# A change to a kernel

A Trainium2 kernel in raw Bass. Each change is traced through the code before it is run; then its result is given, and at the end why.

## The inputs

From the reference program:

~~~python
D_MODEL = 1024
BATCH = 1
SEQ = 512
DEPTH = 2
N_MIXERS = 2
EPS = 1e-6
POOL_WINDOWS = (2, 4, 8, 16)
N_POOL_GROUPS = len(POOL_WINDOWS)
POOL_GROUP_DIM = D_MODEL // N_POOL_GROUPS
HEAD_DIM = 64
N_HEADS = D_MODEL // HEAD_DIM
D_ATTN = N_HEADS * HEAD_DIM
ATTN_PATTERNS = ((128, 1), (512, 4), (2048, 16))
N_ATTN_GROUPS = len(ATTN_PATTERNS)
HEAD_GROUPS = tuple(N_HEADS // N_ATTN_GROUPS + (1 if g < N_HEADS % N_ATTN_GROUPS else 0) for g in range(N_ATTN_GROUPS))
ROPE_THETA = 10000.0
D_FF = -(-8 * D_MODEL // (3 * 256)) * 256
N_POOL_LAYERS = (DEPTH + 1) // 2
N_ATTN_LAYERS = DEPTH // 2
NEG_INF = -1e30
MIX_WIDTH = D_MODEL
SGU_CHUNK = 128
SGU_WIDTH = MIX_WIDTH // 2
SGU_GROUPS = 4
SGU_GROUP_DIM = SGU_WIDTH // SGU_GROUPS
ATT_WIDTH = MIX_WIDTH - SGU_WIDTH
ATT_HEAD_DIM = 64
ATT_HEADS = ATT_WIDTH // ATT_HEAD_DIM
IDX_HEADS = 4
IDX_HEAD_DIM = 64
TOPK_MAX = 256
ROPE_THETA_2 = 500000.0
ROPE_FRACTION = 4
D_FF_2 = 2816
Q_BLOCK = 128
RMS_EPS = 1e-6
def setup_inputs(seed=0):
    out = dict(first_inputs(seed))
    for name, value in second_inputs(seed + 1).items():
        if name != "x":
            out[name + "_2"] = value
    return out
def setup_inputs(seed=0):
    import zlib
    import numpy as np
    out = dict(_drawn_inputs(seed))
    spreads = {}
    factors = {'ada_b_2': 3.999,
     'norm_ffn1_2': 8.0,
     'norm_mix_2': 6.584,
     'sgu_b_2': 8.0,
     'norm_ffn2_2': 8.0,
     'final_norm_2': 2.73}
    for name, (base, spread) in spreads.items():
        noise = np.random.default_rng([zlib.crc32(name.encode()), seed]).standard_normal(out[name].shape)
        drawn = base * np.exp(spread * noise) if base else spread * noise
        out[name] = __import__('jax').numpy.asarray(drawn.astype(out[name].dtype))
    for name, factor in factors.items():
        out[name] = (out[name] * factor).astype(out[name].dtype)
    return out
~~~

## The kernel

This version passes the check below. Parts that the changes do not touch are left out, as marked.

~~~python
from contextlib import ExitStack
import numpy as np
import concourse.bass as bass
from concourse import mybir
P = 128
S = 512
D = 1024
KC = D // P
NB = S // P
DFF = 2816
NF = DFF // P
HD = 64
# ... lines 13 to 15 left out
SLAB = 1024
# ... lines 17 to 21 left out
FR = mybir.dt.float32r
# ... lines 23 to 91 left out
def program(nc, x, norm_mix, norm_ffn, norm_final, pool_w_in, pool_w_group, pool_scale, pool_w_out,
# ... lines 93 to 95 left out
    with ExitStack() as ctx:
# ... lines 97 to 152 left out
        w_hi_more = place("w_hi_more", [P, 2, SLAB], FR, at=ada_at)
        w_lo_more = place("w_lo_more", [P, 2, SLAB], FR, at=ada_at + 2 * SLAB * 4)
# ... lines 155 to 210 left out
        bank = [ctx.enter_context(nc.psum_tensor(f"bank{i}", [P, S], F32)) for i in range(8)]
# ... lines 212 to 221 left out
        s_used = sem("slab_used_by_pe")
# ... lines 223 to 295 left out
        s_sumT = sem("head_sums_turned")
        s_sumA = sem("head_sums_in_token_order")
        s_sumB = sem("head_sums_back")
        s_even = sem("even_chunk_of_a_slab_done")
        s_part = sem("first_part_added_to_x")
        s_ratio = sem("second_mean_over_first_variance")
        s_first = sem("first_half_of_x_turned")
        s_second = sem("second_half_of_x_turned")
        s_gain = sem("final_gain_loaded")
        s_wgt = sem("first_half_of_x_gained")
        s_ssq = sem("token_sum_of_squares_by_act")
        s_ynat2 = sem("y_first_half_scaled_by_act")
        s_t = sem("weight_block_sum_ready")
        s_evac = sem("product_copied_by_act")
        s_comb = sem("products_added")
        s_sil = sem("gate_activated")
        s_mul = sem("gate_times_up_ready")
        s_ssum = sem("h_block_sum_ready")
        s_shi = sem("h_block_sum_hi_ready")
        s_slo = sem("h_block_sum_lo_ready")
        def kview(w):
            return w.rearrange("(k p) c -> p k c", p=P)
        def pairs_of(w, col0, n_pairs):
            v = kview(w)
            return [v[:, 4 * half:4 * half + 4, col0 + 256 * j:col0 + 256 * j + 256]
                    for j in range(n_pairs) for half in range(2)]
        def down_slabs(w):
            v = kview(w)
            return [v[:, 2 * kk:2 * kk + 2, 512 * half:512 * half + 512] for half in range(2) for kk in range(NF // 2)]
        ROTATED = ("q", "k", "iq", "ik")
        A1_GROUPS = [(2, [(kind, 2 * j), (kind, 2 * j + 1)]) for kind in ("q", "k", "v") for j in range(4)]
        A2_GROUPS = [(2, [("iq", 0), ("iq", 1)]), (1, [("ik", 0)])]
        for kind in ("q", "k", "va", "u", "v"):
            A2_GROUPS += [(2, [(kind, 2 * j), (kind, 2 * j + 1)]) for j in range(2)]
        wg = pool_w_group[0].rearrange("g (k p) e -> p (g k) e", p=P)
        n_slabs, n_loads = 0, 0
        N0, R0 = {}, {}
        for name, n in [("pool_in", 8), ("group", 2), ("pool_out", 8), ("ffn0", 66), ("proj0", 24), ("out0", 8),
                        ("ffn1", 66), ("ffn2", 66), ("proj1", 23), ("out1", 8), ("ffn3", 66), ("ffn4", 66),
                        ("proj2", 23), ("out2", 8), ("ffn5", 66)]:
            N0[name], R0[name] = n_slabs, n_loads
            n_slabs += n + (30 if name in [f"ffn{f}" for f in BLOCKED] else 0)
            n_loads += n
        def load_of(n):
            return n - 30 * sum(n >= N0[f"ffn{f}"] + 74 for f in BLOCKED)
        def slab_of(r):
            return r + 30 * sum(r >= R0[f"ffn{f}"] + 44 for f in BLOCKED)
        def raw_slab(n):
            return raw[:, load_of(n) % RAW, :]
        PRODUCT_LOAD = {0: 0, 3: 2, 5: 3}
        PRODUCT_SUM = {1: 1, 2: 2, 4: 3, 6: 4}
# ... lines 347 to 356 stand in the diff
        up_of = [ffn_w_up[0], ffn_w_up[1]] + [None] * 4
        down_of = [ffn_w_down[0], ffn_w_down[1], ffn1_w_out_2[0], ffn2_w_out_2[0], ffn1_w_out_2[1], ffn2_w_out_2[1]]
        for f, w in ((2, ffn1_w_in_2[0]), (3, ffn2_w_in_2[0]), (4, ffn1_w_in_2[1]), (5, ffn2_w_in_2[1])):
            gate_of[f], up_of[f] = w[:, 0:DFF], w[:, DFF:2 * DFF]
        H0 = {name: 8 * i for i, name in enumerate(
            ["n0", "n1", "n2", "attn0", "n3", "n5", "n6", "attn1", "n7", "n8", "n9", "attn2", "n10"])}
        KEPT = [{2: "n5", 3: "n7", 4: "n8", 5: "n10"}[f] for f in BLOCKED]
        HT0 = {name: 8 * i for i, name in enumerate(["n5", "n6", "n7", "n8", "n9", "n10"])}
        SCALED_AFTER = {0: "n0", 1: "n1", 2: "n2", 3: "n3"}
        GAIN_ROW = {0: VEC_ROWS["norm_mix"], 1: VEC_ROWS["norm_ffn"], 2: VEC_ROWS["norm_mix"] + KC, 3: VEC_ROWS["norm_ffn"] + KC}
        X_BANKS = (2, 3, 4, 6)
        def nth(q):
            return q + 1 if q < 4 else q
        def sq_count(q, k):
            return 24 + 2 * k + q - 3 if q in (4, 5) else 8 * (q - 1) + k + 1
        def sum_count(q, k):
            return 7 * (q - 1) + k if q < 4 else (21 + 2 * (k - 1) + q - 3 if q < 6 else 6 * q - 3 + k)
        OT0 = [0, 8, 12]
        SPREAD_BANKS = (6, 7, 4, 5)
        ON0 = [0, 9, 17]
        OUT_BANK = {"pool_out": 4, "out0": 0, "out1": 0, "out2": 0}
        STEP_BANKS = (0, 1, 6, 7)
        MIX_BANKS = (0, 1, 6)
        TILE_U = 15
        SGU_AT = {20: (0, 1), 22: (2, 3)}
        ROUNDS = {12: 1, 13: 1, 14: 2, 15: 3, 16: 3, 17: 2, 18: 2, 19: 2}
        LAST_ROUNDS = {20: 1, 21: 5, 22: 2}
        MIX_ROUNDS = range(0, 8)
        assert sum(ROUNDS.values()) == TOPK // 8 == sum(LAST_ROUNDS.values()) + len(MIX_ROUNDS)
        V0 = [0, 8, 12]
        ACT0 = {"pool": 0} | {f: 8 + NF * f for f in range(6)}
        A0 = []
        for pair_at in range(0, HEAD_GROUPS[0][1], 2):
            for h in (pair_at, pair_at + 1):
                A0.append((h, 0, [(4 * h, 0, 0, 0, P, 0), (4 * h + 1, P, 0, P, 2 * P, P)]))
            for h in (pair_at, pair_at + 1):
                A0.append((h, 3, [(4 * h + 2, 2 * P, P, 0, 2 * P, P), (4 * h + 3, 3 * P, 2 * P, 2 * P, 2 * P, P)]))
        for g in (1, 2):
            for h in range(*HEAD_GROUPS[g]):
                A0.append((h, 0, [(4 * h + r, r * P, r * P, r * P, P, (2 + g) * P) for r in range(4)]))
        LAST_STEP = {h: s for s, (h, _, _) in enumerate(A0)}
        DONE_AT = {s: h for h, s in LAST_STEP.items()}
        V_EARLY = 6
        V_STEP = {12: 6, 15: 7}
        DILATED = HEAD_GROUPS[0][1]
        O_VECTOR = (6, 8, 10, 12)
        ATT = [dict(nh=16, u0=0, h0=0, nu=len(A0), b=a1), dict(nh=8, u0=len(A0), h0=16 - len(O_VECTOR), p0=16, nu=32, b=a2),
               dict(nh=8, u0=len(A0) + 32, h0=24 - len(O_VECTOR), p0=48, nu=32, b=a2)]
        def o_count(h, by_vector):
            return sum((g in O_VECTOR) == by_vector for g in range(h + 1))
# ... lines 407 to 418 left out
        for name in N0:
# ... lines 420 to 422 left out
            elif name.startswith("ffn") and int(name[3:]) not in BLOCKED:
# ... lines 424 to 427 left out
        FILL, at = {}, 2
# ... lines 429 to 448 left out
        def _(sp):
            def load(r, src, i=0, shape=None, wait=True):
                if r >= RAW and wait:
                    last = r - RAW
                    f = next((f for f in BLOCKED if 4 <= last - R0[f"ffn{f}"] < 44), None)
                    if f is None:
                        sp.wait_ge(s_lo, slab_of(last) + 1 + 4 * i)
                    else:
                        blocks_free(f, (last - R0[f"ffn{f}"]) % 4, (last - R0[f"ffn{f}"]) // 4 - 1)
                dst = raw[:, r % RAW, :].rearrange("p (k c) -> p k c", c=shape)
                return sp.dma_start(dst, src).then_inc(s_load[r % RAW], 16)
            def blocks_free(f, x, b):
                if x in (0, 3):
                    sp.wait_ge(s_lo, N0[f"ffn{f}"] + 4 + (1 if x == 0 else 6) + 7 * b)
# ... lines 463 to 471 left out
            def load_ffn(f):
                nb = R0[f"ffn{f}"]
# ... lines 474 to 537 left out
        def _(pool):
# ... lines 539 to 550 left out
            def mix_tables(m):
                pool.wait_ge(s_used, N0[f"proj{m}"])
# ... lines 553 to 566 left out
            def positions(m):
                pool.wait_ge(s_adastep, 8 * N_MOD * (m + 2))
                if 2 * m in BLOCKED:
                    pool.wait_ge(s_used, N0[f"ffn{2 * m}"] + 74)
                pool.dma_start(side["ang"][:, 3, :].bitcast(I32), positions_2[0:1, :].to_broadcast([P, S])).then_inc(s_pos, 16)
            def project_lo(m):
                nb = N0[f"proj{m}"]
# ... lines 574 to 603 left out
        def _(act):
# ... lines 605 to 609 left out
            def split_hi(nb, i=0):
                if nb >= n_slabs:
                    return
                r = load_of(nb)
                act.wait_ge(s_load[r % RAW], 16 * (r // RAW + 1) + 16 * i)
                for m in (1, 2):
                    if nb == N0[f"proj{m}"] + 2:
                        act.wait_ge(s_ik2, 32 * m)
                if nb >= SPL:
                    act.wait_ge(s_used, nb - SPL + 1 + 4 * i)
                nc.scalar.activation(w_hi[:, nb % SPL, :], raw_slab(nb), ACT.Copy).then_inc(s_hi, 1)
# ... lines 621 to 655 left out
            def silu_table():
                nc.scalar.activation(scratch1[:], small[:, 65:66], ACT.Silu)
            def norm_tail(q, hname, shift):
                if q == 5:
                    act.wait_ge(s_ratio, 1)
                    nc.scalar.activation(sd4[:, 0, :], sd4[:, 3, :], ACT.Sqrt, bias=small[:, 65:66])
                    nc.scalar.activation(sd4[:, 2, :], sd4[:, 1, :], ACT.Sqrt).then_inc(s_sd, 1)
                else:
                    act.wait_ge(s_mean, nth(q) - 1)
                    nc.scalar.activation(sd4[:, 0, :], bank[7][:, 0:NB], ACT.Sqrt, bias=small[:, 65:66]).then_inc(s_sd, 1)
                if shift is not None and shift % 72 != 24:
                    silu_table()
                base = H0[hname]
                for k in range(KC):
                    act.wait_ge(s_htmp, HT0[hname] + k + 1)
                    src = h_f[:, k, :] if hname in KEPT else work[:, k % 4, :]
                    if shift is None:
                        nc.scalar.activation(h_hi[:, k, :], src, ACT.Copy).then_inc(s_hhi, 1)
                    else:
                        if k == 0:
                            act.wait_ge(s_mod, 18 if shift < 72 else 36)
                        nc.scalar.activation(h_hi[:, k, :], src, ACT.Identity,
                                             bias=mod[:, shift + k:shift + k + 1]).then_inc(s_hhi, 1)
            def residual_squares(q, ks):
                for k in ks:
                    square_chunk(q, k)
                    if q == 4:
                        square_chunk(5, k)
                    if q in SCALED_AFTER:
                        gained_hi(q, k)
            def act_his(f, kk):
                m = N0[f"ffn{f}"] + 4 + 63
                act.wait_ge(s_mul, 22 * order(f) + 2 * kk + 2)
                if kk < 3:
                    act.wait_ge(s_lo, m + (1, 4, 6)[kk] + 1)
                else:
                    for c in (2 * kk, 2 * kk + 1):
                        act.wait_ge(s_used, m + (1, 2, 4, 5)[(c - 6) // 4] + 1)
                for c in (2 * kk, 2 * kk + 1):
                    nc.scalar.activation(act_hi[:, c, :], act_f[:, c, :], ACT.Copy).then_inc(s_ahi, 1)
            def blocked_ffn(f):
                n, r, o = N0[f"ffn{f}"], R0[f"ffn{f}"], order(f)
                shift = {2: 0, 3: 48, 4: 72, 5: 120}[f]
                l, which = shift // 72, shift % 72 // 48
                def product_hi(p, j, i):
                    m = n + 4 + 7 * p + j
                    if j in PRODUCT_LOAD:
                        x = r + 4 + 4 * p + PRODUCT_LOAD[j]
                        act.wait_ge(s_load[x % RAW], 16 * (x // RAW + 1) + 32 * i)
                        src = raw[:, x % RAW, :]
# ... lines 706 to 713 stand in the diff
                def sum_hi(x):
                    act.wait_ge(s_ssum, 4 * o + x + 1)
                    if x > 1:
                        nc.scalar.activation(s_tile[:, x, 0], sum_f[:, x], ACT.Copy).then_inc(s_shi, 1)
                        return
                    for k in range(4):
                        add = shift_sums[:, l, which, k:k + 1] if x == 0 else mod[:, shift + 4 + k:shift + 5 + k]
                        nc.scalar.activation(s_tile[:, x, 0, k, :], sum_f[:, x, k, :], ACT.Identity, bias=add).then_inc(s_shi, 1)
                def body(p, i, last=False):
                    m, e, muls = n + 4 + 7 * p, 30 * o + 3 * p, 22 * o + 2 * (p + 1)
                    one = bank[(1 + p) % 2]
                    act.wait_ge(s_used, m + 1 + 14 * i)
                    act.wait_ge(s_mul, muls - 1 + 4 * i)
                    nc.scalar.activation(work[:, 0, :], one[:], ACT.Copy).then_inc(s_evac, 1)
                    product_hi(p, 3, i)
                    if last:
                        act_his(f, 0)
                    act.wait_ge(s_used, m + 2 + 14 * i)
                    act.wait_ge(s_mul, muls + 4 * i)
                    nc.scalar.activation(work[:, 1, :], bank[2][:], ACT.Copy).then_inc(s_evac, 1)
                    product_hi(p, 4, i)
                    act.wait_ge(s_used, m + 3 + 14 * i)
                    nc.scalar.activation(work[:, 2, :], one[:], ACT.Copy).then_inc(s_evac, 1)
                    product_hi(p, 5, i)
                    product_hi(p, 6, i)
                    act.wait_ge(s_comb, e + 1 + 6 * i)
                    nc.scalar.activation(work[:, 0, :], work[:, 0, :], ACT.Silu).then_inc(s_sil, 1)
                    if last:
                        act_his(f, 1)
                        split_hi(n + 74)
                        act_his(f, 2)
                        split_hi(n + 75)
                    else:
                        product_hi(p + 1, 0, i)
                        product_hi(p + 1, 1, i)
                    act.wait_ge(s_used, m + 7 + 14 * i)
                    nc.scalar.activation(work[:, 3, :], one[:], ACT.Silu).then_inc(s_sil, 1)
# ... lines 751 to 767 stand in the diff
                body(0, 4)
                body(1, 4, True)
            def ffn(f, q_next):
                nb, at, dt, aa = N0[f"ffn{f}"], AT0[f"ffn{f}"], DT0[f"ffn{f}"], ACT0[f]
                def body(i, first=False):
                    split_hi(nb + 2, i)
                    split_hi(nb + 3, i)
                    if first:
                        deviation(2 * f + 1)
                    for c in range(2):
                        if f < 2:
                            act.wait_ge(s_gate, NF * f + c + 1 + 2 * i)
                            nc.scalar.activation(work[:, c, :], work[:, c, :], ACT.Silu).then_inc(s_actT, 1)
                        else:
                            act.wait_ge(s_used, nb + 2 + 4 * i)
                            nc.scalar.activation(work[:, c, :], bank[c][:], ACT.Silu).then_inc(s_actT, 1)
                    split_hi(nb + 4, i)
                    split_hi(nb + 5, i)
                    for c in range(2):
                        act.wait_ge(s_dveT, dt + c + 1 + 2 * i)
                        nc.scalar.activation(act_hi[:, bass.ds(i * 2 + c, 1), :], work[:, 2 + c:3 + c, :], ACT.Copy).then_inc(s_ahi, 1)
                if f in BLOCKED:
                    blocked_ffn(f)
                    nb += 30
                else:
                    if f < 2:
                        body(0, True)
                    with act.Fori(1 if f < 2 else 0, NF // 2) as i:
                        body(i)
                for s in range(22):
                    if f in BLOCKED and s + 3 < NF // 2:
                        act_his(f, s + 3)
                    if s < 21:
                        split_hi(nb + 44 + s + 2)
                    if f in (2, 4) and s in (17, 19):
                        j = (s - 17) // 2
                        act.wait_ge(s_tab, f - 2 + j + 1)
                        nc.scalar.activation(side["cos"][:, j, :], side["cos"][:, j, :], ACT.Sin).then_inc(s_sin, 1)
                    if 12 <= s < 16 and q_next is not None:
                        residual_squares(q_next, (s - 12,))
                if q_next is None:
                    return
                if q_next not in SCALED_AFTER:
                    root_table()
                residual_squares(q_next, (4, 5, 6))
                split_hi(nb + 67)
                residual_squares(q_next, (7,))
            def out_phase(name, q_next):
                nb = N0[name]
                for j in range(4):
                    split_hi(nb + 2 * j + 2)
                    split_hi(nb + 2 * j + 3)
                    residual_squares(q_next, (2 * j, 2 * j + 1))
            def out_rest(name, q_next):
                nb = N0[name]
                root_table()
                split_hi(nb + 5)
                for j in range(4):
                    if j < 3:
                        split_hi(nb + 6 + j)
                    residual_squares(q_next, (2 * j,))
                    if j == 3:
                        split_hi(nb + 9)
                    residual_squares(q_next, (2 * j + 1,))
            def project(m, groups, bufs):
                nb, at = N0[f"proj{m}"], AT0[f"proj{m}"]
# ... lines 834 to 843 left out
                for g, (slabs, tiles) in enumerate(groups + [(0, [])]):
# ... lines 845 to 848 left out
                    for j in range(slabs):
# ... lines 850 to 852 left out
                        if slot < 23:
                            split_hi(n + 2 + j)
# ... lines 855 to 867 left out
                    if m == 0 and tiles and tiles[0][0] == "v":
                        for _, idx in tiles:
                            act.wait_ge(s_used, n)
# ... lines 871 to 907 left out
                    for kind, idx in tiles:
                        if m == 0 and kind == "v":
                            continue
                        act.wait_ge(s_used, n)
# ... lines 912 to 926 left out
            def mix(m):
                t = ATT[m]
                u0, b_, nu, nh = t["u0"], a2, t["nu"], t["nh"]
                out = N0[f"out{m}"]
# ... lines 931 to 955 left out
                for u in range(nu):
# ... lines 957 to 966 left out
                    if u == 0:
                        split_hi(out + 1)
                    if u in OUT_SPLIT:
                        split_hi(out + OUT_SPLIT[u])
# ... lines 971 to 978 left out
            def dilated_attention():
# ... lines 980 to 1006 left out
                for s in range(n_steps):
                    if s in V_STEP:
                        split_v(V_STEP[s])
                    if s == 9:
                        split_hi(N0["out0"] + 1)
# ... lines 1012 to 1046 left out
            nb = N0["pool_in"]
            split_hi(nb)
            act.wait_ge(s_setup, 1)
            link(nc.scalar.activation(vec[:], bank[5][:, 0:N_VEC], ACT.Copy))
            for k in range(KC):
                gained_hi(0, k)
                if k == 1:
                    split_hi(nb + 1)
# ... lines 1055 to 1058 left out
            split_hi(nb + 2)
            link(nc.scalar.activation(adab[:], bank[5][:, P:P + 2 * N_MOD * KC], ACT.Copy))
            split_hi(nb + 3)
            nc.scalar.activation(cact[:], vec[:, VEC_ROWS["c"]:VEC_ROWS["c"] + KC], ACT.Silu).then_inc(s_vec, 1)
            for j in range(4):
                if j < 3:
                    split_hi(nb + 4 + 2 * j)
# ... lines 1066 to 1068 left out
                if j < 3:
                    split_hi(nb + 5 + 2 * j)
            nb = N0["group"]
            for j in range(2):
                split_hi(nb + j + 2)
                for c in range(4 - 4 * j, 8 - 4 * j):
                    act.wait_ge(s_used, nb + j + 1)
# ... lines 1076 to 1078 left out
            ffn(0, 2)
# ... lines 1080 to 1082 left out
            ffn(1, 4)
# ... lines 1084 to 1086 left out
            for l in range(2):
                q = 5 + 3 * l
                ffn(2 + 2 * l, q + 1)
# ... lines 1090 to 1094 left out
                ffn(3 + 2 * l, q + 3 if l == 0 else None)
# ... lines 1096 to 1117 left out
        def _(dve):
# ... lines 1119 to 1130 left out
            def add_square(q, k):
# ... lines 1132 to 1140 left out
                V.tensor_tensor(total, total, part, ALU.add).then_inc(s_sum, 1)
                if q == 4:
                    add_square(5, k)
            def rstd_columns(q):
                inv = sd4[:, 1, :]
                if q == 5:
                    first = sd4[:, 3, :]
                    dve.wait_ge(s_mean, nth(q) - 1)
                    link(V.tensor_scalar(first, bank[7][:, 0:NB], EPS, None, ALU.add))
# ... lines 1150 to 1164 left out
            def norm_tail(q, hname, gains, shift=None):
# ... lines 1166 to 1171 left out
                for k in range(KC + 1):
# ... lines 1173 to 1177 left out
                    if k:
# ... lines 1179 to 1181 left out
                        V.scalar_tensor_tensor(out=h_lo[:, c, :], in0=normed(c), scalar=sh,
                                               in1=h_hi[:, c, :].bitcast(F32), op0=ALU.add, op1=ALU.subtract)\
                            .then_inc(s_hlo, 1)
            def residual(c, src, gate):
                V.scalar_tensor_tensor(out=xT[:, c, :], in0=src, scalar=1.0 if gate is None else gate[:, c:c + 1],
                                       in1=xT[:, c, :], op0=ALU.mult, op1=ALU.add).then_inc(s_x, 1)
            def act_los(f, kk):
                for c in (2 * kk, 2 * kk + 1):
                    dve.wait_ge(s_ahi, ACT0[f] + c + 1)
                    V.tensor_tensor(act_lo[:, c, :], act_f[:, c, :], act_hi[:, c, :].bitcast(F32), ALU.subtract).then_inc(s_alo, 1)
            def blocked_ffn(f):
                n, r, o = N0[f"ffn{f}"], R0[f"ffn{f}"], order(f)
                shift = {2: 0, 3: 48, 4: 72, 5: 120}[f]
                l, which = shift // 72, shift % 72 // 48
                def loaded(p, x, i):
                    a = r + 4 + 4 * p + x
                    dve.wait_ge(s_load[a % RAW], 16 * (a // RAW + 1) + 32 * i)
                    return raw[:, a % RAW, :]
                def weight_sum(p, j, i):
                    t = 40 * o + 4 * p + 8 * i
                    if j == 1:
                        low, up = loaded(p, 0, i), loaded(p, 1, i)
                        ins = V.tensor_tensor(t_sum[1][:], up, low, ALU.subtract)
                    elif j == 2:
                        up = loaded(p, 3, i)
                        dve.wait_ge(s_t, t + 1)
                        ins = V.tensor_tensor(t_sum[2][:], up, t_sum[1][:], ALU.subtract)
                    elif j == 4:
                        up, low = loaded(p, 3, i), loaded(p, 1, i)
                        ins = V.tensor_tensor(t_sum[4][:], up, low, ALU.subtract)
                    else:
                        up = loaded(p, 2, i)
                        dve.wait_ge(s_t, t + 2)
                        ins = V.tensor_tensor(t_sum[6][:], up, t_sum[2][:], ALU.subtract)
                    ins.then_inc(s_t, 1)
                def product_lo(p, j, i):
                    dve.wait_ge(s_hi, n + 4 + 7 * p + j + 1 + 14 * i)
                    src = raw[:, (r + 4 + 4 * p + PRODUCT_LOAD[j]) % RAW, :] if j in PRODUCT_LOAD else t_sum[j][:]
                    hi, lo = product_slab(f, j)
                    V.tensor_tensor(lo, src, hi.bitcast(F32), ALU.subtract).then_inc(s_lo, 1)
                def sum_lo(x):
                    if x > 1:
                        dve.wait_ge(s_shi, 10 * o + 8 + x - 1)
                        V.tensor_tensor(s_tile[:, x, 1], sum_f[:, x], s_tile[:, x, 0].bitcast(F32), ALU.subtract).then_inc(s_slo, 1)
                        return
                    for k in range(4):
                        dve.wait_ge(s_shi, 10 * o + 4 * x + k + 1)
                        add = shift_sums[:, l, which, k:k + 1] if x == 0 else mod[:, shift + 4 + k:shift + 5 + k]
                        V.scalar_tensor_tensor(out=s_tile[:, x, 1, k, :], in0=sum_f[:, x, k, :], scalar=add,
                                               in1=s_tile[:, x, 0, k, :].bitcast(F32), op0=ALU.add, op1=ALU.subtract).then_inc(s_slo, 1)
                def body(p, i, last=False):
# ... lines 1233 to 1239 stand in the diff
                    def times(at, other, half):
                        dve.wait_ge(s_sil, sil + half + 1 + 4 * i)
                        dve.wait_ge(s_comb, e + 3 + 6 * i)
                        V.tensor_tensor(act_f[:, bass.ds(i * 4 + 2 * b, 2), 256 * half:256 * half + 256],
                                        work[:, at, :].rearrange("p (c s) -> p c s", c=2),
                                        work[:, other, :].rearrange("p (c s) -> p c s", c=2), ALU.mult).then_inc(s_mul, 1)
                    product_lo(p, 3, i)
                    weight_sum(p, 6, i)
                    product_lo(p, 4, i)
# ... lines 1249 to 1264 stand in the diff
                        split_lo(n + 75)
                    else:
                        product_lo(p + 1, 1, i)
                        weight_sum(p + 1, 2, i)
                        product_lo(p + 1, 2, i)
                        weight_sum(p + 1, 4, i)
                    times(3, 1, 1)
                def block(k0, q0):
                    return h_f[:, k0:k0 + 4, q0:q0 + 256]
                split_lo(n + 2)
                V.tensor_tensor(sum_f[:, 0], block(0, 256), block(4, 256), ALU.add).then_inc(s_ssum, 1)
# ... lines 1276 to 1298 stand in the diff
                body(0, 4)
                body(1, 4, True)
            def ffn(f, q_next, gate):
                nb, at, dt, aa = N0[f"ffn{f}"], AT0[f"ffn{f}"], DT0[f"ffn{f}"], ACT0[f]
                late = 1 if f < 2 else 0
                done = N_MOD * f - late
                def ada_half(i, half):
                    dve.wait_ge(s_adaload[half], 16 * (done + 1) + 16 * i)
                    for j in range(4):
                        k = 4 * half + j
                        if k:
                            dve.wait_ge(s_adastep, 8 * done + k + 8 * i)
                        w = ada_w[:, half, j, :]
                        if k == 0:
                            ins = V.tensor_scalar(ada_acc[:], w, cact[:, 0:1], None, ALU.mult)
                        else:
                            ins = V.scalar_tensor_tensor(out=ada_acc[:], in0=w, scalar=cact[:, k:k + 1], in1=ada_acc[:],
                                                         op0=ALU.mult, op1=ALU.add)
                        ins.then_inc(s_adastep, 1)
                def body(i, ada, first=False):
                    split_lo(nb + 2, i)
                    if ada:
                        ada_half(i, 0)
                    split_lo(nb + 3, i)
                    if first:
                        rstd_columns(2 * f + 1)
                        dve.wait_ge(s_spread, 2 * f + 2)
                        V.tensor_copy(rstd_all[:], bank[6][:]).then_inc(s_wide, 1)
                        dve.wait_ge(s_wide, f + 1)
                    if f < 2:
                        for c in range(2):
                            dve.wait_ge(s_used, nb + 2 + 4 * i)
                            V.tensor_tensor(work[:, c, :], bank[c][:], rstd_all[:], ALU.mult).then_inc(s_gate, 1)
                    if ada:
                        ada_half(i, 1)
                    if ada:
                        dve.wait_ge(s_adastep, 8 * done + 8 + 8 * i)
                        V.transpose(ada_turned[:].rearrange("p b r -> p (b r)"), ada_acc[:]).then_inc(s_adaturn, 1)
                        dve.wait_ge(s_adaturn, done + 1 + i)
                        V.tensor_reduce(ada_cols[:], ada_turned[:], AX_X, ALU.add).then_inc(s_adacols, 1)
                    split_lo(nb + 4, i)
                    split_lo(nb + 5, i)
                    dve.wait_ge(s_alo, aa + 2 * i)
                    if f < 2:
                        for c in range(2):
                            dve.wait_ge(s_used, nb + 4 + 4 * i)
                            V.tensor_tensor(work[:, 2 + c, :], bank[2 + c][:], rstd_all[:], ALU.mult).then_inc(s_up, 1)
                    for c in range(2):
                        dve.wait_ge(s_actT, at + c + 1 + 2 * i)
                        if f < 2:
                            dve.wait_ge(s_up, NF * f + c + 1 + 2 * i)
                            V.tensor_tensor(work[:, 2 + c, :], work[:, 2 + c, :], work[:, c, :], ALU.mult).then_inc(s_dveT, 1)
                        else:
                            dve.wait_ge(s_used, nb + 4 + 4 * i)
# ... lines 1353 to 1357 left out
                    if ada:
                        dve.wait_ge(s_adamm, done + 1 + i)
                        for r in range(4):
                            rows = slice(32 * r, 32 * r + 32)
                            ins = V.tensor_tensor(mod[rows, bass.ds(i * 4 + 4 * done, 4)],
                                                  bank[5][rows, 0:S // 32].rearrange("p (j r) -> p r j", r=4)[:, r, :],
                                                  adab[rows, bass.ds(i * 4 + 4 * done, 4)], ALU.add)
# ... lines 1365 to 1387 left out
                def down_done(half, c):
                    if c < 3:
                        dve.wait_ge(s_down, 6 * f + 3 * half + c + 1)
                    else:
                        dve.wait_ge(s_used, nb + 44 + 11 * (half + 1))
# ... lines 1393 to 1425 left out
            def modulation_gains(l):
                m = 72 * l
                dve.wait_ge(s_mod, 18 * (l + 1))
                for n, (vecname, sc) in enumerate((("f1", 8), ("mix2", 32), ("f2", 56))):
                    r = VEC_ROWS[vecname] + 8 * l
                    ins = V.scalar_tensor_tensor(out=coefs[:, l, n, :], in0=mod[:, m + sc:m + sc + 8], scalar=1.0,
                                                 in1=vec[:, r:r + 8], op0=ALU.add, op1=ALU.mult)
# ... lines 1433 to 1435 left out
                for n, s in enumerate((0, 48)):
                    V.tensor_tensor(shift_sums[:, l, n, :], mod[:, m + s:m + s + 4], mod[:, m + s + 4:m + s + 8], ALU.add)
                V.tensor_scalar(coefs[:, l, 3, :], mod[:, m + 16:m + 24], 0.5, None, ALU.mult)
                link(V.tensor_scalar(coefs[:, l, 4, :], mod[:, m + 64:m + 72], 0.5, None, ALU.mult))
            def out_phase(name, q_next, gate):
                nb, dt = N0[name], DT0[name]
                for j in range(4):
# ... lines 1443 to 1445 left out
                    for c in (2 * j, 2 * j + 1):
                        dve.wait_ge(s_used, nb + 2 * j + 2)
# ... lines 1448 to 1454 left out
            def rope_tables(m, step):
# ... lines 1456 to 1463 left out
                if step % 2:
                    magic = 1.5 * 2.0 ** 23
                    link(V.tensor_scalar(t, ang, 1.0 / (2.0 * np.pi), quarter, ALU.mult, ALU.add))
                    link(V.tensor_scalar(t, t, magic, None, ALU.add))
                    link(V.tensor_scalar(t, t, -magic, None, ALU.add))
                    return
                src = ang
                for part in two_pi_parts():
                    link(V.scalar_tensor_tensor(out=r, in0=t, scalar=-part, in1=src, op0=ALU.mult, op1=ALU.add))
                    src = r
                if quarter:
                    link(V.tensor_scalar(r, r, float(np.pi / 2), None, ALU.add))
                V.tensor_scalar(side["cos"][:, j, :], r, pi, -pi, ALU.min, ALU.max).then_inc(s_tab, 1)
                dve.wait_ge(s_tab, 2 * (m - 1) + j + 1)
            def project(m, groups, bufs):
                nb = N0[f"proj{m}"]
# ... lines 1480 to 1503 left out
                def posts(tiles):
# ... lines 1505 to 1507 left out
                    for kind, idx in tiles:
# ... lines 1509 to 1526 left out
                        V.tensor_tensor(rot, rot, bufs["turned"][:], ALU.add).then_inc(s_rot, 1)
# ... lines 1528 to 1554 left out
                def index_sums(x0):
                    for x in (x0, x0 + 1):
# ... lines 1557 to 1564 left out
                        V.scalar_tensor_tensor(out=w, in0=work[:, x % 2, 0:(b + 1) * P], scalar=bufs["wi"][:, b, h:h + 1],
                                               in1=bufs["causal"][:, TRI[b]:TRI[b + 1]] if h == 0 else w,
                                               op0=ALU.mult, op1=ALU.add).then_inc(s_idx, 1)
# ... lines 1568 to 1632 left out
            def sgu(m, bufs, g):
# ... lines 1634 to 1637 left out
                link(V.tensor_tensor(dst.rearrange("p (n t) -> p n t", t=P), mixed[:].rearrange("p (n t) -> p n t", t=P),
                                     bufs["bbc"][:, g:g + 1, :].to_broadcast([P, NB, P]), ALU.add))
# ... lines 1640 to 1645 left out
            def mask_scores(m, u):
# ... lines 1647 to 1652 left out
                V.tensor_tensor_reduce(out=scores, in0=scores,
                                       in1=a2["masks"][:, 0, TRI[b]:TRI[b + 1]], scale=-(HD ** -0.5), scalar=3e38,
                                       op0=ALU.add, op1=ALU.min, accum_out=a2["nmx"][:, u:u + 1]).then_inc(s_masked, 1)
            def mix(m, gate):
                t = ATT[m]
                u0, bufs, nu, nh = t["u0"], a2, t["nu"], t["nh"]
                out = N0[f"out{m}"]
# ... lines 1660 to 1688 left out
                def add_part(c):
                    if c % 2 == 0:
                        dve.wait_ge(s_even, 8 * (m - 1) + c // 2 + 1)
                    else:
                        dve.wait_ge(s_used, out + c // 2 + 1)
                    V.scalar_tensor_tensor(out=xT[:, c, :], in0=bank[7 - 2 * (c % 2)][:], scalar=gate[:, c:c + 1],
                                           in1=xT[:, c, :], op0=ALU.mult, op1=ALU.add).then_inc(s_part, 1)
# ... lines 1696 to 1725 left out
            def out_rest(name, q_next, gate):
                nb, e = N0[name], 8 * (int(name[3:]) - 1) + 4
                split_lo(nb + 5)
                for j in range(4):
                    if j < 3:
                        split_lo(nb + 6 + j)
                    for c in (2 * j, 2 * j + 1):
                        if c % 2 == 0:
                            dve.wait_ge(s_even, e + j + 1)
                        else:
                            dve.wait_ge(s_used, nb + 4 + j + 1)
# ... lines 1737 to 1740 left out
            def mask_step(s):
                dve.wait_ge(s_scmm, s + 1)
                for u, _, _, off, n, mask in A0[s][2]:
                    scores = bank[STEP_BANKS[s % 4]][:, off:off + n]
                    ins = V.tensor_tensor_reduce(out=scores, in0=scores, in1=a1["masks"][:, mask:mask + n], scale=-(HD ** -0.5),
                                                 scalar=3e38, op0=ALU.add, op1=ALU.min, accum_out=sum_col(0, u))
                ins.then_inc(s_masked, 1)
            def dilated_attention():
# ... lines 1749 to 1762 left out
                for s in range(n_steps):
                    if s in V_STEP:
                        split_v(V_STEP[s])
                    if s == 10:
                        split_lo(N0["out0"] + 1)
# ... lines 1768 to 1794 left out
                for g, (lo, hi) in enumerate(HEAD_GROUPS):
                    last = V.tensor_reduce(F[:, 3, :, g:g + 1], ex[:, :, lo:hi], AX_X, ALU.add)
                link(last)
                link(V.tensor_reduce(tot, wsum, AX_X, ALU.add))
# ... lines 1799 to 1827 left out
            link(V.tensor_reduce(quarter_sum[:, 0:32], ident.rearrange("p (g c) -> p c g", c=32), AX_X, ALU.add))
            link(V.tensor_copy(quarter_sum[:, 32:P].rearrange("p (n c) -> p n c", c=32),
                               quarter_sum[:, 0:32].unsqueeze(1).to_broadcast([P, 3, 32])))
            nb = N0["pool_in"]
# ... lines 1832 to 1853 left out
            def window(j, n):
# ... lines 1855 to 1858 left out
                for step in range(g + 1):
                    sh, dst = 2 ** step, winA[:, step % 2, :]
                    before = winA[:, (step - 1) % 2, :] if step else uP[:, c, :]
                    link(V.tensor_tensor(dst[:, 16:16 + S], before[:, 16:16 + S], before[:, 16 - sh:16 + S - sh], ALU.add))
# ... lines 1863 to 1872 left out
            for j in range(4):
                dve.wait_ge(s_used, nb + 2 * j + 2)
# ... lines 1875 to 1885 left out
            nb = N0["group"]
# ... lines 1887 to 1894 left out
            ffn(0, 2, None)
# ... lines 1896 to 1898 left out
            ffn(1, 4, None)
            norm_tail(5, "n5", coefs[:, 0, 0, :], 0)
            for l in range(2):
                q = 5 + 3 * l
                ffn(2 + 2 * l, q + 1, coefs[:, l, 3, :])
# ... lines 1904 to 1908 left out
                ffn(3 + 2 * l, q + 3 if l == 0 else None, coefs[:, l, 4, :])
# ... lines 1910 to 1914 left out
            link(V.tensor_tensor_reduce(out=work[:, 2, :], in0=bank[4 + b][:], in1=work[:, 3, :], scale=1.0, scalar=0.0,
                                        op0=ALU.mult, op1=ALU.add, accum_out=token_sums[:, NB + b:NB + b + 1]))
            dve.wait_ge(s_ssq, NB + 3)
            V.tensor_tensor(token_sums[:, 2 * NB:3 * NB], token_sums[:, 0:NB], token_sums[:, NB:2 * NB], ALU.add).then_inc(s_ratio, 1)
# ... lines 1919 to 1925 left out
        def _(pe):
# ... lines 1927 to 1937 left out
            def first_pair(nb, banks, mh, ml, hi_ready, lo_ready, between=None):
                def both(k, parts):
                    hi, lo = slab(nb + k // 4, 256)
                    for c in range(2):
# ... lines 1942 to 1946 left out
                        else:
                            ins = T.matmul(dst, wh, ml[:, k, :], start=False, stop=k == KC - 1)
                            if k % 4 == 3 and c == 1:
                                ins.then_inc(s_used, 1)
# ... lines 1951 to 1961 left out
            def half_pair(nb, half, banks, mh, ml, ready=None, i=0, midway=None):
# ... lines 1963 to 1975 left out
                ins.then_inc(s_used, 1)
# ... lines 1977 to 2015 left out
            def blocked_ffn(f, hname):
                n, o = N0[f"ffn{f}"], order(f)
# ... lines 2018 to 2024 left out
                def product(p, j, i):
                    m, e, b = n + 4 + 7 * p + j, 30 * o + 3 * p, p + 1
                    one = bank[(1 + p) % 2]
                    dst = (one, bank[2], one, bank[3], one, bank[2], one)[j]
# ... lines 2029 to 2039 left out
                    if isinstance(i, int) and i == 0 and p == 0 and j in (1, 2, 4, 5):
# ... lines 2041 to 2051 left out
                    ins.then_inc(s_used, 1)
# ... lines 2053 to 2065 left out
            def ffn(f, hname):
                nb, at, dt, aa = N0[f"ffn{f}"], AT0[f"ffn{f}"], DT0[f"ffn{f}"], ACT0[f]
                late = 1 if f < 2 else 0
                done = N_MOD * f - late
                def body(i, ada, first=False):
# ... lines 2071 to 2088 left out
                    if ada:
                        pe.wait_ge(s_adacols, done + 1 + i)
                        if f or not isinstance(i, int):
# ... lines 2092 to 2110 left out
                def down(half, kk, i=0, loop=False, signal=False):
# ... lines 2112 to 2128 left out
                    ins.then_inc(s_used, 1)
# ... lines 2130 to 2142 left out
            def out_phase(name, mh, ml, ready, free, between=None):
                nb, dt = N0[name], DT0[name]
# ... lines 2145 to 2155 left out
            def project(m, groups, bufs, hname):
                nb, at = N0[f"proj{m}"], AT0[f"proj{m}"]
# ... lines 2158 to 2198 left out
                for g, (slabs, tiles) in enumerate(groups):
# ... lines 2200 to 2217 left out
                    else:
# ... lines 2219 to 2223 left out
                        ins.then_inc(s_used, 1)
# ... lines 2225 to 2277 left out
            def first_part(m, step):
                i, c, j = step // 8, step // 4 % 2, step % 4
                n = N0[f"out{m}"] + i
# ... lines 2281 to 2295 left out
                if step % 8 == 7:
                    ins.then_inc(s_used, 1)
# ... lines 2298 to 2351 left out
            def out_rest(m):
                nb, end = N0[f"out{m}"] + 4, ATT[m]["u0"] + ATT[m]["nu"]
                pe.wait_ge(s_pt, end)
                pe.wait_ge(s_exp, end)
                for i in range(4):
# ... lines 2357 to 2368 left out
                    ins.then_inc(s_used, 1)
# ... lines 2370 to 2464 left out
            nb = N0["pool_in"]
# ... lines 2466 to 2472 left out
            nb = N0["group"]
            pe.wait_ge(s_ones, 3)
            for j in range(2):
# ... lines 2476 to 2489 left out
                ins.then_inc(s_used, 1)
            out_phase("pool_out", act_hi, act_lo, (s_alo, 0), [(s_alo, 4)])
            ffn(0, "n1")
# ... lines 2493 to 2496 left out
            ffn(1, "n3")
            mean(5)
            for l in range(2):
                q = 5 + 3 * l
                ffn(2 + 2 * l, ["n5", "n8"][l])
# ... lines 2502 to 2506 left out
                ffn(3 + 2 * l, ["n7", "n10"][l])
# ... lines 2508 to 2538 left out
~~~

## The check

Each version is built for the chip and then run in the instruction-level simulator with its race detector on. The run must end, and the outputs must be finite and agree with the reference within bounds. A version can fail by a data race, a semaphore race, a deadlock, NaN or inf, wrong values, a read of memory that it has not written, or a refusal by the build. The simulator fills memory that was never written with NaN and refuses most reads of bytes that still belong to an earlier tile.

## Change 1, to the kernel above

~~~diff
--- before.py
+++ after.py
@@ -347,10 +347,10 @@
         SLOT_BACK = (3, 3, 3, 7, 4, 4, 4)
         def product_slab(f, j):
             q = (0, 1, 2, 3, 0, 1, 2)[j]
-            if q < 2:
-                q = (N0[f"ffn{f}"] + q) % 2
+            if q > 1:
+                q = (N0[f"ffn{f}"] + 3 - q) % 2
                 return w_hi[:, q, :], w_lo[:, q, :]
-            return w_hi_more[:, q - 2, :], w_lo_more[:, q - 2, :]
+            return w_hi_more[:, q, :], w_lo_more[:, q, :]
         def order(f):
             return BLOCKED.index(f)
         gate_of = [ffn_w_gate[0], ffn_w_gate[1]] + [None] * 4
@@ -706,8 +706,9 @@
                     else:
                         act.wait_ge(s_t, 40 * o + 4 * p + PRODUCT_SUM[j] + 8 * i)
                         src = t_sum[j][:]
-                    if p == 0 and j < 2 and isinstance(i, int) and i == 0:
-                        act.wait_ge(s_used, n + 2 + j + 1)
+                    if p == 0 and j < 3 and isinstance(i, int) and i == 0:
+                        if j == 2:
+                            act.wait_ge(s_used, n + 4)
                     else:
                         act.wait_ge(s_used, m - SLOT_BACK[j] + 1 + 14 * i)
                     nc.scalar.activation(product_slab(f, j)[0], src, ACT.Copy).then_inc(s_hi, 1)
@@ -751,17 +752,18 @@
                     if not last:
                         product_hi(p + 1, 2, i)
                 split_hi(n + 2)
+                split_hi(n + 3)
+                product_hi(0, 0, 0)
                 sum_hi(0)
                 sum_hi(1)
-                split_hi(n + 3)
+                product_hi(0, 1, 0)
                 for c in range(2):
                     act.wait_ge(s_used, n + 2)
                     act.wait_ge(s_hlo, H0[{2: "n5", 3: "n7", 4: "n8", 5: "n10"}[f]] + KC)
                     nc.scalar.activation(work[:, c, :], bank[c][:], ACT.Silu).then_inc(s_sil, 1)
                 sum_hi(2)
+                product_hi(0, 2, 0)
                 sum_hi(3)
-                for j in range(3):
-                    product_hi(0, j, 0)
                 with act.Fori(0, 4) as i:
                     body(0, i)
                     body(1, i)
@@ -1233,7 +1235,7 @@
                     m, e, b = n + 4 + 7 * p, 30 * o + 3 * p, p + 1
                     one = bank[(1 + p) % 2]
                     sil = 22 * o + 2 * b
-                    def add(at, src, j, copied, nth_sum):
+                    def add(at, src, j, copied):
                         dve.wait_ge(s_evac, e + copied + 6 * i)
                         dve.wait_ge(s_used, m + j + 1 + 14 * i)
                         V.tensor_tensor(work[:, at, :], work[:, at, :], src[:], ALU.add).then_inc(s_comb, 1)
@@ -1249,16 +1251,16 @@
                     if last:
                         act_los(f, 0)
                     product_lo(p, 5, i)
-                    add(0, bank[3], 3, 1, 1)
+                    add(0, bank[3], 3, 1)
                     product_lo(p, 6, i)
-                    add(1, one, 4, 2, 2)
+                    add(1, one, 4, 2)
                     if last:
                         act_los(f, 1)
                         split_lo(n + 74)
                     else:
                         weight_sum(p + 1, 1, i)
                         product_lo(p + 1, 0, i)
-                    add(2, bank[2], 5, 3, 3)
+                    add(2, bank[2], 5, 3)
                     times(0, 2, 0)
                     if last:
                         act_los(f, 2)
@@ -1276,23 +1278,23 @@
                 dve.wait_ge(s_ssum, 4 * o + 1)
                 V.tensor_tensor(sum_f[:, 1], sum_f[:, 0], block(0, 0), ALU.subtract).then_inc(s_ssum, 1)
                 split_lo(n + 3)
+                product_lo(0, 0, 0)
+                weight_sum(0, 1, 0)
+                sum_lo(0)
                 V.tensor_tensor(sum_f[:, 2], block(0, 0), block(0, 256), ALU.subtract).then_inc(s_ssum, 1)
+                product_lo(0, 1, 0)
                 dve.wait_ge(s_ssum, 4 * o + 2)
                 V.tensor_tensor(sum_f[:, 3], block(4, 0), sum_f[:, 1], ALU.subtract).then_inc(s_ssum, 1)
-                sum_lo(0)
                 sum_lo(1)
-                weight_sum(0, 1, 0)
-                sum_lo(2)
-                sum_lo(3)
                 weight_sum(0, 2, 0)
-                product_lo(0, 0, 0)
                 for c in range(2):
                     dve.wait_ge(s_sil, 22 * o + c + 1)
                     dve.wait_ge(s_used, n + 4)
                     V.tensor_tensor(act_f[:, c, :], work[:, c, :], bank[2 + c][:], ALU.mult).then_inc(s_mul, 1)
-                product_lo(0, 1, 0)
+                weight_sum(0, 4, 0)
                 product_lo(0, 2, 0)
-                weight_sum(0, 4, 0)
+                sum_lo(2)
+                sum_lo(3)
                 with dve.Fori(0, 4) as i:
                     body(0, i)
                     body(1, i)
~~~

### Trace

1. Hunks in order.
   - `product_slab`: q 0 and 1 move to `w_hi_more[q]`/`w_lo_more[q]`. q 2 and 3 move to `w_hi`/`w_lo` at `(N0 + 3 - q) % 2`.
   - `product_hi`: the entry waits on `s_used` change. For p=0, i=0, j 0 and 1 have none and j=2 waits n+4.
   - ACT prologue of `blocked_ffn`: `split_hi(n+3)` and products 0, 1, 2 are interleaved with `sum_hi` (`s_hi`, `s_shi`, `s_sil`).
   - `add`: an unused parameter `nth_sum` goes, at the definition and three calls.
   - DVE prologue: `product_lo`, `weight_sum`, `sum_lo` and the `sum_f` sums are reordered (`s_lo`, `s_t`, `s_slo`, `s_ssum`, `raw`, `t_sum`).

2. Slot mapping. Write n for `N0[ffn f]`. The modulus 2 here and `% SPL` in `split_hi` agree if SPL is 2 (its line is left out).
   - Products 0 and 4 share more[0], and 1 and 5 share more[1].
   - Products 2 and 6 share w_hi[(n+1)%2], and 3 is alone in w_hi[n%2].
   - The classes of j are the old ones, so `SLOT_BACK = (3,3,3,7,4,4,4)` still names the previous occupant. For j=6, m-4 is j=2. For j=2 of the next p, m-3 is j=6.

3. Entry to w_hi. Can j=2 overwrite slab n+3, which sits in (n+3)%2 = (n+1)%2?
   - It waits `act.wait_ge(s_used, n + 4)`, meaning slab n+3 is used.
   - Product 3 takes the slot of slab n+2, and its own wait is only n+7-7+1 = n+1. However, `body(0, i)` first runs `act.wait_ge(s_used, m + 1 + 14 * i)` with m=n+4, which is n+5 at i=0. That wait closes it.
   - The lo halves follow through `dve.wait_ge(s_hi, ...)`.

4. Exit from w_hi. The last block (p=1, i=4) holds products n+67 to n+73.
   - `split_hi(n+74)` takes slot n%2, last used by j=3, index n+70. Its wait n+73 is ample.
   - `split_hi(n+75)` takes slot (n+1)%2, last used by j=6, index n+73. Its wait is n+75-2+1 = n+74, exactly enough.
   - That wait is an unchanged line, so it adds no new cycle.

5. Entry to more[0] and more[1] at `ada_at`. Earlier the first write there was j=2 behind s_used n+4. Now j=0 stands behind `split_hi(n+3)`, which waits n+2. Which other buffers lie at `ada_at`, and who reads them last, is left out. `positions` still waits n+74 before writing the side table after the FFN, which suggests the overlap and covers the exit. The entry stays open but has no printed opponent.

6. Deadlock walk through the prologue, with counts.
   - ACT raises s_hi to n+3, n+4, then n+5 with product 0, before any `sum_hi`.
   - DVE issues `split_lo(n+2)`, sums 0 and 1, and `split_lo(n+3)`. It then issues `product_lo(0,0)`, which needs n+5 and gets it, and `weight_sum(0,1)`, which makes s_t 40·o+1.
   - ACT `sum_hi(0)` and `sum_hi(1)` need s_ssum 4·o+2, already given. `product_hi(0,1)` needs s_t 40·o+1, given.
   - DVE `sum_lo(0)` needs s_shi 10·o+4, given. `product_lo(0,1)` needs n+6, given.
   - ACT's SiLUs feed DVE's multiplies. `product_hi(0,2)` needs s_t 40·o+2, which DVE issued before the multiplies.
   - DVE `product_lo(0,2)` needs n+7, and `sum_lo(2)` needs s_shi 10·o+9, which ACT's `sum_hi(2)` gives.
   - The s_hi, s_lo, s_t and s_slo orders remain monotone in their indices. No cycle appears in the printed lines.

7. `weight_sum(0,4)` now runs before `product_lo(0,2)`. Might `t_sum[4]` share bytes with `t_sum[2]`? The declarations are left out, but `weight_sum(p, 6)` reads `t_sum[2]` after sum 4 in every block, so sharing would already destroy it. It closes.

8. Raw slots. Who frees the raw slot of load r+4 (x=0, block 0)?
   - Its readers are `product_hi(0,0)`, `product_lo(0,0)` (since `PRODUCT_LOAD` maps 0 to 0) and `weight_sum(0,1)` through `low, up = loaded(p, 0, i), loaded(p, 1, i)`.
   - The load that reuses the slot runs `blocks_free(f, 0, 0)`: `if x in (0, 3): sp.wait_ge(s_lo, N0[...] + 4 + (1 if x == 0 else 6) + 7 * b)`. That is s_lo ≥ n+5.
   - s_lo reaches n+5 when `product_lo(0,0)` ends.

9. Before the change `weight_sum(0,1)` stood ahead of `product_lo(0,0)` on DVE, so n+5 came after both reads. The loop body keeps that order: `weight_sum(p + 1, 1, i)` then `product_lo(p + 1, 0, i)`. The new prologue turns it round: `product_lo(0, 0, 0)` then `weight_sum(0, 1, 0)`. SP may pass its wait while `weight_sum(0,1)` still reads 1024 fp32 of that slot, or has not begun because load 1 is late.

10. Does another wait order it? The reusing load is number r+4+RAW. In index order the one ahead of it reuses r+3, an ordinary slab freed at s_lo n+4, which is earlier still. ACT and PE give SP nothing here in printed lines. The Trainium skill's DMA page says engine and DMA ports to SBUF are independent and that order comes from semaphores, so the write and the read are unordered. The rest of `blocks_free` and `load_ffn` is left out; a wait on s_t or another load order there could cover it, but the printed branch for x=0 needs only s_lo.

11. The x=3 slot: freed at n+10, `product_lo(0,5)`, while sums 2 and 4 run before the loop. It closes. The free lines for x=1 and x=2 are left out. Their last reads are sums 4 and 6, still after the other readers of those slots except `product_lo(0,3)`, which precedes sum 6 in the body as before.

12. The `add` change: all three calls drop the fifth argument, and the body never used it in the printed lines. It closes.

13. Weighing. Slots, counts and waits hold except one: the release of raw slot x=0 of block 0 relies on `weight_sum` preceding `product_lo`, and the prologue now reverses them. The next load into that slot has no printed order after the DVE read, which the race detector should report before any value differs. The entry to `ada_at` is a weaker second candidate of the same class. The forecast is a data race, with the left-out SP lines as the main doubt.

Verdict before the run: it fails with a data race (chance of passing: 17 in 100).

### Result

The version failed with a data race.

~~~text
RaceCondition: Single-core race (core 0)
WRITE(raw_52) without proper synchronization with prior op READ(raw_52) which is DVE instruction #2031, but this WRITE is only synchronized with DVE instructions through #2030. The current op is SDMA packets on HWDGE queue of SP (qSPDynamicHW) engines 0,1,2,3,4,5,6,7,8,9,10,11,12,13,14,15 (#363 on engine 0).
Prior Instruction I-7246 : DVE TensorTensor wait:S[slab_loaded_slot2]>=1408 out=[dt.float32@t_sum1_81_set:[[1024, 128], [1, 1024]]] in=[dt.float32@raw_52_set+2048:[[4096, 128], [1, 1024]], dt.float32@raw_52_set+1024:[[4096, 128], [1, 1024]]] op=AluOpType.subtract  update:S[weight_block_sum_ready]++1
Current Instruction I-683 :  SP DMACopy out=[dt.float32@raw_52_set+1024:[[4096, 128], [256, 4], [1, 256]], R64[SP_bcreg0_lo:SP_bcreg0_hi]] in=[dt.float32@in_ffn1_w_in_2_dram_set:R[SP_tmp_681][[5632, 128], [720896, 4], [1, 256]], R64[SP_bcreg0_lo:SP_bcreg0_hi]] queue=qSPDynamicHW mode=Copy oob_is_err=True cce_op=AluOpType.bypass single_packet=False ant_dge_precooked=True  update:S[slab_loaded_slot1]+=16
~~~

## Trying a fix

Steps 8 to 10 found this. SP's I-683 refills raw slot 1, synchronized with DVE only through #2030, `product_lo(0, 0, 0)`; I-7246, #2031, is `weight_sum(0, 1, 0)`, still reading `raw_52` at +1024. The sum must precede the product whose `s_lo` increment frees x=0.

~~~diff
--- before.py
+++ after.py
@@ -1279,6 +1279,6 @@
                 V.tensor_tensor(sum_f[:, 1], sum_f[:, 0], block(0, 0), ALU.subtract).then_inc(s_ssum, 1)
                 split_lo(n + 3)
+                weight_sum(0, 1, 0)
                 product_lo(0, 0, 0)
-                weight_sum(0, 1, 0)
                 sum_lo(0)
                 V.tensor_tensor(sum_f[:, 2], block(0, 0), block(0, 256), ALU.subtract).then_inc(s_ssum, 1)
~~~

The `s_lo` count n+5 now follows both DVE reads of the x=0 slot, as in the loop body, so the refill is ordered. `weight_sum(0, 1, 0)` needs only loads x=0 and x=1, neither of which needs `product_lo(0, 0, 0)`, so no cycle arises and every count stays. The remaining risk is a hidden fault at the earlier entry into `w_hi_more`, `w_lo_more` or `t_sum[4]`, whose neighbours are left out; passing is more likely. Chance of passing: 79 in 100.

The patched version passed the check.

The run confirms that the swap suffices in the simulator's check; it was not run on a chip. The patch cures the fault and gives up one reversal. "The sum must precede the product" is too strong: a wait in `blocks_free` for `s_t` at 40·o + 4·b + 1 when x=0 would also order the refill. That the loads need no `product_lo(0, 0, 0)` depends on RAW, whose line is left out. The message gives it: a row of `raw_52` has 4096 elements, four slabs of 1024. Loads x=0 and x=1 then reuse the slots of loads r and r+1, freed at `s_lo` n+1 and n+2.

## Why change 1 failed

The deciding rule comes from the code: a wait on `s_lo` orders a reader only if the reader precedes the counted increment. Earlier, `weight_sum(0, 1, 0)` did so by queue order. The read could go wrong on a chip too (not run): the Trainium skill's SBUF page separates engine and DMA ports. A 1024-element fp32 `tensor_tensor` takes about 1224 ns by its formula, against an HWDGE first byte near 600 ns.

The trace in hindsight. The forecast before the first run was right. Steps 8 and 9 decided it and hold: the x=0 release at n+5 and the reversed prologue order. A phrase in step 11 is off: `product_lo(0,3)` is no exception, since sum 6 follows it too. Step 10 credits the separate ports of engines and DMA to the DMA page, but the SBUF page states them. Step 5 places the write of the side table after the FFN. The count n+74 is reached after the last product n+73, while the 22 down slabs of the FFN are still to come. Recounts agree: n+10 for x=3, n+70 and n+73 for the last products, 10·o+9 for `sum_lo(2)`. Step 10 left open whether unseen SP lines covered the read; the message settles that they do not. Step 5's doubt about `ada_at` rested on left-out lines; the patched version keeps that mapping and entry and passed the check. Step 2 assumed SPL is 2, and steps 7 and 11 also leaned on left-out lines.

To carry over. When a prologue is reordered around slots freed by a counted semaphore, find which instruction raises the count that frees each slot, and check that every reader of that slot, on whatever queue, is still ordered before that increment, or that another wait before the refill covers it.
